# A change to a kernel

A Trainium2 kernel in raw Bass. Each change is traced through the code before it is run; then its result is given, and at the end why.

## The inputs

From the reference program:

~~~python
D_MODEL = 1024
BATCH = 1
SEQ = 512
DEPTH = 1
N_MEM = 256
XATTN_HEADS = 4
XATTN_HEAD_DIM = D_MODEL // XATTN_HEADS
D_FF = 2816
GLA_HEADS = 4
GLA_DK = 64
GLA_DV = 128
GLA_KEY_W = GLA_HEADS * GLA_DK
GLA_VAL_W = GLA_HEADS * GLA_DV
GATE_RANK = 16
GATE_TAU = 16.0
CHUNK = 64
CONV_W = 512
CONV_K = 3
D_MIX = GLA_VAL_W + CONV_W
EPS = 1e-6
IN_SPLITS = (GLA_KEY_W, GLA_KEY_W, GLA_VAL_W, GLA_VAL_W, GATE_RANK, GATE_RANK,
             CONV_W, CONV_W, CONV_W)
D_IN = sum(IN_SPLITS)
DEPTH_2 = 2
Q_BLOCK = 128
ROPE_THETA = 500000.0
ROPE_FRACTION = 4
NORM_EPS = 1e-6
N_MIXERS = 2
DIFF_HEAD_DIM = 64
DIFF_HEADS = D_MODEL // (2 * DIFF_HEAD_DIM)
DIFF_V_DIM = 2 * DIFF_HEAD_DIM
DSA_HEAD_DIM = 64
DSA_HEADS = D_MODEL // DSA_HEAD_DIM
DSA_Q_RANK = D_MODEL // 4
IDX_HEADS = 8
IDX_DIM = 64
TOPK_MAX = 256
D_FF_2 = 4 * D_MODEL
N_DIFF_LAYERS = (DEPTH_2 + 1) // 2
N_DSA_LAYERS = DEPTH_2 // 2
_drawn_inputs = setup_inputs
def setup_inputs(seed=0):
    out = dict(first_inputs(seed))
    for name, value in second_inputs(seed + 1).items():
        if name != "x":
            out[name + "_2"] = value
    return out
def setup_inputs(seed=0):
    import zlib
    import numpy as np
    out = dict(_drawn_inputs(seed))
    spreads = {}
    factors = {'ffn1_norm': 3.234,
     'gla_norm': 5.326,
     'conv_b': 3.649,
     'xattn_norm': 8.0,
     'mem_norm': 6.105,
     'ffn2_norm': 5.36,
     'diff_q_norm_2': 4.326,
     'diff_k_norm_2': 4.337,
     'diff_lam_k1_2': 5.726,
     'diff_subln_2': 3.516,
     'dsa_cq_norm_2': 7.414,
     'dsa_q_norm_2': 8.0,
     'dsa_k_norm_2': 8.0}
    for name, (base, spread) in spreads.items():
        noise = np.random.default_rng([zlib.crc32(name.encode()), seed]).standard_normal(out[name].shape)
        drawn = base * np.exp(spread * noise) if base else spread * noise
        out[name] = __import__('jax').numpy.asarray(drawn.astype(out[name].dtype))
    for name, factor in factors.items():
        out[name] = (out[name] * factor).astype(out[name].dtype)
    return out
~~~

## The kernel

This version passes the check below. Parts that the changes do not touch are left out, as marked.

~~~python
from collections import namedtuple
from contextlib import ExitStack
import numpy as np
import concourse.bass as bass
from concourse import mybir
F32 = mybir.dt.float32
F32R = mybir.dt.float32r
I32 = mybir.dt.int32
ACT = mybir.ActivationFunctionType
ALU = mybir.AluOpType
AX_X = mybir.AxisListType.X
ts, ds = bass.ts, bass.ds
P = 128
S = 512
D = 1024
KT = D // P
ST = S // P
NMEM = 256
MT = NMEM // P
BLK = 16 * P
FF1, FF2 = 2816, 4096
EPS = 1e-6
NEG = -1.0e30
GONE = -3.0e38
# ... lines 25 to 31 stand in the diff
SH, IH, TOPK = 16, 8, 128
ROT = 8
# ... lines 34 to 55 left out
    def __init__(self, name, swiglu, tiles, scale, entry, gain, half=0):
        self.name, self.swiglu, self.tiles, self.scale = name, swiglu, tiles, scale
        self.entry, self.gain, self.half = entry, gain, half
        self.up_blocks = tiles if swiglu else tiles // 2
        self.down_blocks = tiles // 2
# ... lines 61 to 64 left out
MLP = [Pass("mlp", False, FF2 // P // 2, 1.0, 5 + 2 * (i // 2), ("norm_mlp_2", 8 * (i // 2)), i) for i in range(4)]
# ... lines 66 to 70 left out
def plan(stop):
    at, b, tile, upd, down = {}, 0, 0, 1, 0
    stages = [SWIGLU1, ("mix", MIX_BLOCKS), ("x", X_BLOCKS), SWIGLU2, "final", ("diff", DIFF_BLOCKS),
              MLP[0], MLP[1], ("dsa", DSA_BLOCKS), MLP[2], MLP[3]]
    for n, st in enumerate(stages[:stop]):
        if isinstance(st, Pass):
# ... lines 77 to 81 left out
            upd, down = upd + 1, down + KT - 1
# ... lines 83 to 93 left out
def row_banks(diff_b):
    banks, n = [], 0
    for g in range(6):
        for st in range(ST):
# ... lines 98 to 106 left out
def dsa_bank_full(b, group, st):
    last = {G_CQ: b + 2, G_K0: b + 5, G_IQ: b + 4, G_Q1: b + 6, G_K1: b + 8, G_V0: b + 10, G_V1: b + 12}
# ... lines 109 to 123 left out
        self.eng, self.sem, self.n = eng, sem, 0
# ... lines 125 to 127 left out
    def link(self, ins):
        self.done(ins)
        self.eng.wait_ge(self.sem, self.n)
    def wait(self):
        self.eng.wait_ge(self.sem, self.n)
NBUF = 3
def two_blocks(nc, dram, out, stop=11):
    stages, at, nblocks, nupd = plan(stop)
    bank_ends = row_banks(at["diff"][0] if "diff" in at else 0)
    K = 1024
    XT, HH, HL, ARENA, RAW, WHI = 0, 16 * K, 32 * K, 48 * K, 136 * K, 160 * K
    SG, SQ, RSTD, T1, CONST = 184 * K, 192 * K, 196 * K, 198 * K, 202 * K
    ctx = ExitStack()
    with ctx:
        def put(name, shape, offset, dt=F32):
            return nc.alloc_sbuf_tensor_at(name, shape, dt, offset=offset + 2 * K)
        def arena(name, shape, kb, dt=F32):
            return put(name, shape, ARENA + kb * K, dt)
        def sem(name):
            return ctx.enter_context(nc.semaphore(name))
# ... lines 148 to 154 left out
        xT = put("xT", [P, KT, S], XT)
        hh = put("hh", [P, KT, S], HH, F32R)
        hl = put("hl", [P, KT, S], HL, F32R)
        raw = [put(f"raw{i}", [P, BLK], RAW + 8 * K * i) for i in range(NBUF)]
        wlo = [put(f"wlo{i}", [P, BLK], RAW + 8 * K * i, F32R) for i in range(NBUF)]
        whi = [put(f"whi{i}", [P, BLK], WHI + 8 * K * i, F32R) for i in range(NBUF)]
        sg = put("sg", [P, 4, S], SG)
        sq = put("sq", [P, 2, S], SQ)
        rstd = put("rstd", [P, S], RSTD)
        t1 = put("t1", [P, 2, S], T1)
        ident = const("ident", [P, P])
        ones = const("ones", [P, P])
# ... lines 167 to 182 left out
        c_rs = const("c_rs", [P, 4, 32])
        c_w = const("c_w", [P, 4, 32])
        c_u = const("c_u", [P, 32])
# ... lines 186 to 192 left out
        gh = arena("gh", [P, 22, S], 0, F32R)
        gl = arena("gl", [P, 22, S], 44, F32R)
# ... lines 195 to 205 stand in the diff
        m_g = arena("m_g", [P, 2, 2, S], 32)
        m_b = arena("m_b", [P, 2, 2, S], 40)
        m_state = arena("m_state", [P, 2, 2, NCH, GDV], 32)
# ... lines 209 to 217 left out
        m_lo = arena("m_lo", [P, KT, S], 48, F32R)
# ... lines 219 to 225 stand in the diff
        x_kT = arena("x_kT", [P, KT, NMEM], 16)
        x_v = arena("x_v", [P, MT, D], 24)
# ... lines 228 to 260 left out
        c_o = put("c_o", [P, 2, S], SG)
        o_h = arena("o_h", [P, KT, S], 16, F32R)
        o_l = arena("o_l", [P, KT, S], 32, F32R)
# ... lines 264 to 269 stand in the diff
        s_lo = sem("s_lo")
        s_used = sem("s_used")
# ... lines 272 to 275 left out
        s_x = sem("s_x")
        s_mvar = sem("s_mvar")
# ... lines 278 to 281 left out
        s_el = sem("s_el")
# ... lines 283 to 291 left out
        s_gl = sem("s_gl")
# ... lines 293 to 306 stand in the diff
        s_mz = sem("s_mz")
# ... lines 308 to 328 left out
        s_mo = sem("s_mo")
# ... lines 330 to 335 stand in the diff
        s_mfin = sem("s_mfin")
# ... lines 337 to 414 left out
        def width(b):
            d = b - at["dsa"][0] if "dsa" in at else -1
            return {0: 4 * 328, 1: 4 * 328, 3: BLK // 2}.get(d, BLK)
        def transfers(b):
# ... lines 419 to 424 stand in the diff
            return sum(lo_pieces(i) for i in range(b))
# ... lines 426 to 448 left out
        def up_src(w, c0=0):
            v = cols_of(w)
            return lambda i: v[:, :, ds(c0 + i * 256, 256)]
# ... lines 452 to 457 left out
        wdram = {n: dram[n][0] for n in (
# ... lines 459 to 463 left out
        def _(sp):
            def load(b, src):
                if b >= NBUF:
                    sp.wait_ge(s_used, b - NBUF + 1)
                n = int(np.prod(src.shape[1:]))
                dst = raw[b % NBUF][:, 0:n].rearrange("p (k n) -> p k n", n=src.shape[-1])
                sp.dma_start(dst, src).then_inc(s_raw[b % NBUF], 16)
            def load_parts(b, srcs):
                sp.wait_ge(s_used, b - NBUF + 1)
# ... lines 473 to 475 left out
                for src in srcs:
                    sp.dma_start(dst[:, :, c0:c0 + src.shape[-1]], src).then_inc(s_raw[b % NBUF], 16)
# ... lines 478 to 485 left out
            def parameters():
                for name, rows in list(PARAM_ROWS.items())[1:]:
# ... lines 488 to 492 left out
                    sp.dma_start(prow[at0:at0 + rows, :], v).then_inc(s_in, 16)
                sp.dma_start(posi[:, :], dram["positions_2"][0].rearrange("(t p) -> p t", p=P),
                             allow_slow_non_contiguous=True).then_inc(s_in2, 16)
                for name, n in ROWP.items():
                    sp.dma_start(rowp[:, ROWP_AT[name]:ROWP_AT[name] + n],
                                 dram[name][0:1, :].broadcast_to([P, n])).then_inc(s_in2, 16)
                sp.wait_ge(s_vconst, NVC)
# ... lines 500 to 516 stand in the diff
                            load(3, up_src(u)(1))
                            b = stream(4, [up_src(g, 512), up_src(u, 512)], stage.iters - 2)
                        else:
                            b = stream(b, [up_src(g), up_src(u)], stage.iters)
                        down, k0 = wdram[stage.name + "_w_down"], 0
                    else:
                        layer, part = stage.half // 2, stage.half % 2
                        up = dram["mlp_w1_2"][layer]
                        b = stream(b, pairs(up_src(up, part * FF2 // 2)), stage.iters)
                        down, k0 = dram["mlp_w2_2"][layer], part * stage.tiles
# ... lines 527 to 564 left out
                else:
# ... lines 566 to 576 left out
                    wo = wdram["dsa_w_out_2"]
                    for k in range(2):
                        for c0 in (0, 512):
                            load(b, wide_src(wo, c0)(k))
# ... lines 581 to 591 stand in the diff
            nc.gpsimd.memset(ones[:, :], 1.0).then_inc(s_pl, 1)
            nc.gpsimd.memset(carry[:, :], 1.0).then_inc(s_pl, 1)
# ... lines 594 to 610 left out
            nc.gpsimd.memset(carry[:, 0:S:CH], 0.0).then_inc(s_const, 1)
            cut = [0]
# ... lines 613 to 620 stand in the diff
                    cut[0] += 1
            def square_sum(e, b):
                for t in range(1, KT):
# ... lines 624 to 628 left out
                    first = sg[:, 0, :] if t == 1 else sq[:, 0, :]
                    nc.gpsimd.tensor_tensor(sq[:, 0, :], first, sg[:, t % 4, :], ALU.add).then_inc(s_eacc, 1)
            def x_sums(b):
                o, e = b - OUT_BLOCKS, E_X
                def add(t):
# ... lines 634 to 636 left out
                    first = sg[:, 0, :] if t == 1 else sq[:, 0, :]
                    nc.gpsimd.tensor_tensor(sq[:, 0, :], first, sg[:, t % 4, :], ALU.add).then_inc(s_eacc, 1)
# ... lines 639 to 688 left out
            def head_scaled(h):
# ... lines 690 to 695 left out
                nc.gpsimd.tensor_scalar(u, u, 1.5, None, ALU.add).then_inc(s_dny, 1)
# ... lines 697 to 711 left out
            for stage in stages:
# ... lines 713 to 718 left out
                if isinstance(stage, Pass) and stage.half % 2 == 0:
                    split_to(stage.b + 1 if stage.b else 0)
                    square_sum(stage.entry, stage.b)
                elif stage == ("dsa", DSA_BLOCKS):
                    dsa(at["dsa"][0])
            split_to(nblocks - 1)
# ... lines 725 to 731 stand in the diff
                    act.wait_ge(s_raw[i], landed(made[0]))
                    nc.scalar.activation(whi[i][:, 0:width(made[0])], raw[i][:, 0:width(made[0])], ACT.Copy)\
                        .then_inc(s_hi, 1)
                    made[0] += 1
            def prep_part(b, q):
                assert made[0] == b
                i = b % NBUF
                if q == 0:
                    act.wait_ge(s_raw[i], landed(b))
                r = nc.scalar.activation(whi[i][:, ts(q, 512)], raw[i][:, ts(q, 512)], ACT.Copy)
                if q == 3:
                    r.then_inc(s_hi, 1)
                    made[0] += 1
            def copy(dst, src, s, scale=1.0):
                nc.scalar.activation(dst, src, ACT.Copy, scale=scale).then_inc(s, 1)
            def rsqrt(dst, w, s):
                ac.link(nc.scalar.activation(dst, w, ACT.Ln, scale=-2.0))
# ... lines 749 to 756 stand in the diff
                    nc.scalar.activation(hh[:, t, :], xT[:, t, :], ACT.Copy, scale=entry_gain(p, t))\
                        .then_inc(s_eh, 1)
                    if p.entry == E_DIFF:
                        nc.scalar.activation(a_xsq[:, t, :], xT[:, t, :], ACT.Square).then_inc(s_esq, 1)
                    else:
                        if t >= 4:
                            act.wait_ge(s_eacc, acc_at(p.entry) + max(t - 4, 1))
                        nc.scalar.activation(sg[:, t % 4, :], xT[:, t, :], ACT.Square).then_inc(s_esq, 1)
            def ffn(p):
                prep_to(p.b + 1 if p.b else 0)
                if p.half % 2 == 0:
# ... lines 768 to 770 left out
                    act.wait_ge(s_ehalf, p.entry + 1)
# ... lines 772 to 811 left out
            def mix(b, upd):
# ... lines 813 to 827 left out
                half = 0.5 / 16.0
# ... lines 829 to 843 left out
                for n in range(4):
# ... lines 845 to 847 left out
                    nc.scalar.activation(m_r[:, n, :], ps[:, 2 + n, :], ACT.Silu).then_inc(s_mr, 1)
# ... lines 849 to 864 left out
                for h in range(GH):
                    act.wait_ge(s_mo, h + 1)
                    if h >= 2:
# ... lines 868 to 877 stand in the diff
                    nc.scalar.activation(m_hi[:, k, :], src, ACT.Copy).then_inc(s_mhi, 1)
            def xattn(b, upd):
                o = b - OUT_BLOCKS
                at_block = {what: b + n + 1 for n, what in enumerate(X_ORDER)}
                def memory_high(t):
                    act.wait_ge(s_xmT, t // 2 * 2 + 2)
                    nc.scalar.activation(x_mh[:, t, :], ps[:, 6 + t % 4 // 2, ts(t % 2, NMEM)], ACT.Copy,
                                         scale=col("mem_norm", t)).then_inc(s_xmh, 1)
                def x_tile(t):
                    act.wait_ge(s_x, 8 * (upd - 1) + t + 1)
# ... lines 888 to 891 left out
                    nc.scalar.activation(sg[:, t % 4, :], xT[:, t, :], ACT.Square).then_inc(s_esq, 1)
# ... lines 893 to 963 left out
            def row_bank(k, dst, sqr=True):
                act.wait_ge(*row_bank_ready(k))
                scale = dr[:, 4 + k % 4:5 + k % 4]
# ... lines 967 to 1015 left out
                def squares(h):
                    act.wait_ge(s_dor, h + 1)
                    if h:
                        act.wait_ge(s_doss, h)
                    nc.scalar.activation(d_osq[:, :], d_o[:, h % 2, :], ACT.Square).then_inc(s_dosq, 1)
# ... lines 1021 to 1173 left out
            def row_rstd2(g):
                act.wait_ge(s_rvar, 7 + g)
                rsqrt(c_rs[:, g, :], c_w[:, g, :], s_rrs2)
            for stage in stages:
                if isinstance(stage, Pass):
# ... lines 1179 to 1187 stand in the diff
                nc.tensor.matmul(dst, w_hi, x_hi, start=start, stop=False)
                nc.tensor.matmul(dst, w_hi, x_lo, start=False, stop=False)
# ... lines 1190 to 1200 stand in the diff
                        pe.wait_ge(*ready(k))
                    for j in range(2):
                        c = slice(k * 256 + j * P, k * 256 + (j + 1) * P)
                        r = mm3(ps[:, banks[j], 0:n], whi[w][:, c], wlo[w][:, c], xh[:, k, 0:n], xl[:, k, 0:n],
                                k == 0, k == KT - 1)
                r.then_inc(s_used, 1)
            def down_part(p, d, banks, last):
# ... lines 1208 to 1213 stand in the diff
                    if last and n < KT - 1:
                        r.then_inc(s_down, 1)
                return r
            def down(p):
                b = p.b + p.up_blocks
# ... lines 1219 to 1227 left out
                for d in range(2, p.down_blocks):
                    use(b + d)
                    down_part(p, d, range(KT), d == p.down_blocks - 1).then_inc(s_used, 1)
            def square_total(p):
# ... lines 1232 to 1242 stand in the diff
                        pe.wait_ge(s_sg, before + 2)
# ... lines 1244 to 1250 stand in the diff
                        pe.wait_ge(s_gl, before + p.step)
                    if r == 1 and p.half % 2 == 0:
                        pe.wait_ge(s_ehalf, p.entry + 1)
# ... lines 1254 to 1260 stand in the diff
                            .then_inc(s_tr0, 1)
                down(p)
            def out_part(b, j, ready, xh, xl, k0=0, k1=KT, order=range(KT)):
                use(b + j)
                w = (b + j) % NBUF
                for i in range(k0, k1):
                    k = order[i]
                    if j == 0:
                        pe.wait_ge(ready[0], ready[1] + i)
                    for n in range(2):
# ... lines 1271 to 1273 left out
                        if i == KT - 1:
                            r.then_inc((s_down, s_used)[n], 1)
            pe.wait_ge(s_const, 1)
            pe.wait_ge(s_in0, 16)
            nc.tensor.transpose(ps[:, 7, 0:8], prow0[:, :], ident[0:8, 0:8]).then_inc(s_tr0, 1)
# ... lines 1279 to 1286 left out
            def mix(b, upd):
                x0, wz, wq = 8 * (upd - 1), b % NBUF, (b + 1) % NBUF
# ... lines 1289 to 1306 left out
                def gates():
# ... lines 1308 to 1313 left out
                def turn_keys():
# ... lines 1315 to 1322 left out
                def chunk_sums(d):
                    pe.wait_ge(s_mktc, 4)
                    if d:
                        pe.wait_ge(s_mst, 14)
                    for j in range(2):
                        for n in range(NCH):
                            rows = slice(CH * (n % 2), CH * (n % 2) + CH)
                            for h in range(2):
                                r = nc.tensor.matmul(
                                    ps[CH * h:CH * h + CH, (0, 1, 6, 7)[2 * j + n % 2], ts(n // 2, GDV)],
                                    m_kst_row[rows, d, j, n // 2, CH * h:CH * h + CH],
                                    m_v[rows, n // 2, ts(2 * j + h, GDV)], start=True, stop=True)
                        r.then_inc(s_mds, 1)
                def products(h):
# ... lines 1337 to 1340 left out
                    rows = slice(CH * (h % 2), CH * (h % 2) + CH)
                    for d in range(2):
                        for st in range(ST):
                            r = nc.tensor.matmul(ps[:, (0, 1, 6, 7)[2 * (h % 2) + d], ts(st, P)],
# ... lines 1345 to 1357 stand in the diff
                    r.then_inc(s_used, 1)
                pe.wait_ge(s_mqk, 2)
                up_block(b + 5, (2, 3), hh, hl, S)
# ... lines 1361 to 1370 stand in the diff
                up_block(b + 9, (2, 3), hh, hl, S)
# ... lines 1372 to 1374 left out
                up_block(b + 10, (4, 5), hh, hl, S)
# ... lines 1376 to 1384 stand in the diff
                                         start=st == 0, stop=False, skip_group_check=True)
                    for d in range(2):
                        for n in (range(1, NCH), range(NCH - 1))[d]:
                            r = nc.tensor.matmul(ps[:, bank, ts(n, CH)], m_state[rows, d, h // 2, n, :],
# ... lines 1389 to 1401 stand in the diff
                            c = t % 2 * NMEM + m * P
                            r = nc.tensor.transpose(ps[:, 6 + t % 4 // 2, c:c + P], x_mrow[:, m, ts(t, P)],
                                                    ident[:, :])
                        r.then_inc(s_xmT, 1)
                out_part(b + MIX_BLOCKS, 0, (s_mfin, 1), m_hi, m_lo, order=MIX_OUT)
# ... lines 1407 to 1414 left out
            def xattn(b, upd):
                x0 = 8 * (upd - 1)
# ... lines 1417 to 1555 left out
                def squares(st, k):
                    row, part = divmod(4 * st + k, 2)
                    for t in range(4 * part, 4 * part + 4):
                        r = nc.tensor.matmul(ps[:, 7, 2 * row:2 * row + 2], a_xsq[:, t, ts(row, P)], gsq[:, t, :],
                                             start=t == 0, stop=t == KT - 1)
                    if row == ST - 1 and part:
                        r.then_inc(s_ess, 1)
# ... lines 1563 to 1697 left out
            def dsa(b, upd):
# ... lines 1699 to 1813 left out
                def scores(p):
# ... lines 1815 to 1817 left out
                    for a in range(2):
                        rows = slice(64 * a, 64 * a + 64)
# ... lines 1820 to 1884 left out
                for p in range(32):
# ... lines 1886 to 1894 left out
                    f, part = divmod(p - 2, 4)
# ... lines 1896 to 1902 left out
                pe.wait_ge(s_x, 8 * upd + 8)
# ... lines 1904 to 1907 left out
                for n in range(4):
                    out_tile(b + 14, n, (7,), n).then_inc(s_used if n == 3 else s_down, 1)
# ... lines 1910 to 1912 left out
                use(b + 15)
                for n in range(4, 8):
                    out_tile(b + 15, n, range(4, 8), n).then_inc(s_used if n == 7 else s_down, 1)
            for stage in stages:
                if isinstance(stage, Pass):
# ... lines 1918 to 1930 stand in the diff
            dv = Chain(dve, s_dv)
            def split_lo(dst, src, hi, s):
                V.tensor_tensor(dst, src, hi.bitcast(F32), ALU.subtract).then_inc(s, 1)
            def half(w, ss, n, s):
                V.tensor_scalar(w, ss, -0.5 / n, -0.5 * EPS, ALU.mult, ALU.add).then_inc(s, 1)
            def refine(y, w, u):
                dv.link(V.tensor_tensor(u, y, y, ALU.mult))
                dv.link(V.tensor_tensor(w, w, u, ALU.mult))
                dv.link(V.scalar_tensor_tensor(out=y, in0=w, scalar=1.5, in1=y, op0=ALU.add, op1=ALU.mult))
            def update_tile(n, down, b_last, out, scale=1.0):
                if out in ("diff", "dsa"):
                    dve.wait_ge(*((s_used, b_last + n // 4) if n % 4 == 3 else (s_down, down + n - n // 4 + 1)))
                elif out:
                    dve.wait_ge(*((s_used, b_last - 3 + n // 2 + 1) if n % 2 else (s_down, down + n // 2 + 1)))
                else:
# ... lines 1946 to 1951 stand in the diff
            def entry(p, tile):
                def lo(t):
                    dve.wait_ge(s_eh, 8 * p.entry + t + 1)
                    V.scalar_tensor_tensor(out=hl[:, t, :], in0=xT[:, t, :], scalar=entry_gain(p, t),
                                           in1=hh[:, t, :].bitcast(F32), op0=ALU.mult, op1=ALU.subtract)\
                        .then_inc(s_el, 1)
# ... lines 1958 to 1962 left out
            def entry_factor(p):
                dve.wait_ge(s_ess, p.entry + 1)
                half(t1[:, 0, :], ps[:, 7, :], D, s_ehalf)
                dve.wait_ge(s_erstd, p.entry + 1)
                refine(rstd[:, :], t1[:, 0, :], t1[:, 1, :])
            def ffn(p):
                for r in range(p.iters):
                    bank, k0 = 4 * (r % 2), p.step * r
                    if p.swiglu:
# ... lines 1972 to 1984 left out
                        for n in range(2):
                            dve.wait_ge(s_gh, p.tile + k0 + n + 1)
# ... lines 1987 to 1992 stand in the diff
                                                       in1=rstd[:, :], op0=ALU.max, op1=ALU.mult).then_inc(s_v, 1)
                            for n in range(2 * j, 2 * j + 2):
                                dve.wait_ge(s_gh, p.tile + k0 + n + 1)
                                split_lo(gl[:, k0 + n, :], ps[:, bank + n, :], gh[:, k0 + n, :], s_gl)
# ... lines 1997 to 2038 left out
            def mix(b, upd, tile):
# ... lines 2040 to 2130 left out
                def masked(h):
# ... lines 2132 to 2140 left out
                    V.tensor_tensor(m_att[:, h, :], m_att[:, h, :], t1[:, 0, :], ALU.add).then_inc(s_matc, 1)
# ... lines 2142 to 2148 left out
                def convolved(t):
                    w = [col("conv_w", 4 * i + t) for i in range(3)]
                    c, u = m_conv[:, t, :], m_u[:, t, :]
                    dve.wait_ge(s_mu, t + 1)
                    dv.link(V.tensor_scalar(c, u, w[1], col("conv_b", t), ALU.mult, ALU.add))
                    dv.link(V.scalar_tensor_tensor(out=c[:, 1:S], in0=u[:, 0:S - 1], scalar=w[0], in1=c[:, 1:S],
                                                   op0=ALU.mult, op1=ALU.add))
                    V.scalar_tensor_tensor(out=c[:, 0:S - 1], in0=u[:, 1:S], scalar=w[2], in1=c[:, 0:S - 1],
                                           op0=ALU.mult, op1=ALU.add).then_inc(s_mconv, 1)
# ... lines 2158 to 2161 left out
                convolved(1)
                masked(2)
                masked(3)
                gated(1)
# ... lines 2166 to 2181 stand in the diff
                    src = m_r[:, k, :] if k < GH else m_u[:, k - GH, :]
                    split_lo(m_lo[:, k, :], src, m_hi[:, k, :], s_mfin)
# ... lines 2184 to 2192 stand in the diff
                        dve.wait_ge(s_mcr, t + 1)
                        V.tensor_tensor(m_u[:, t, :], m_conv[:, t, :], ps[:, 2 + t, :], ALU.mult).then_inc(s_mn, 1)
# ... lines 2195 to 2197 left out
            def xattn(b, upd, tile):
                def low(t):
                    dve.wait_ge(s_eh, 8 * E_X + t + 1)
                    V.scalar_tensor_tensor(out=hl[:, t, :], in0=xT[:, t, :], scalar=col("xattn_norm", t),
                                           in1=hh[:, t, :].bitcast(F32), op0=ALU.mult, op1=ALU.subtract)\
                        .then_inc(s_el, 1)
# ... lines 2204 to 2234 left out
                def max_(h):
                    dve.wait_ge(s_xs, h + 1)
                    bank = 6 - 2 * (h % 2)
                    banks = ps[:, bank:bank + 2, :].rearrange("p b (q m) -> p (b q) m", m=NMEM)
# ... lines 2239 to 2523 left out
            for stage in stages:
                if isinstance(stage, Pass):
# ... lines 2526 to 2534 left out
                    last, p = stage.b + stage.up_blocks + stage.down_blocks - 1, stage
# ... lines 2536 to 2547 left out
                b, upd, dn = at[name]
                if name in ("mix", "x"):
                    {"mix": mix, "x": xattn}[name](b, upd, tile)
                else:
# ... lines 2552 to 2562 stand in the diff
    from concourse.bass_utils import run_bass_kernel_spmd
    nc = bacc.Bacc("TRN2", target_bir_lowering=False, num_devices=1, dynamic_dma_scratch_size=1024)
    arrays, dram = {}, {}
    for name in inputs:
        a = np.ascontiguousarray(inputs[name])
        arrays["in_" + name] = a
        dram[name] = nc.dram_tensor("in_" + name, a.shape, mybir.dt.from_np(a.dtype), kind="ExternalInput").ap()
# ... lines 2570 to 2572 left out
~~~

## The check

Each version is built for the chip and then run in the instruction-level simulator with its race detector on. The run must end, and the outputs must be finite and agree with the reference within bounds. A version can fail by a data race, a semaphore race, a deadlock, NaN or inf, wrong values, a read of memory that it has not written, or a refusal by the build. The simulator fills memory that was never written with NaN and refuses most reads of bytes that still belong to an earlier tile.

## Change 1, to the kernel above

~~~diff
--- before.py
+++ after.py
@@ -25,7 +25,7 @@
 LN_SET, SILU_SET = "natural_log_exp_and_others", "silu_and_others"
 SIGMOID_SET = "sigmoid_and_others"
 GH, GDK, GDV, CH = 4, 64, 128, 64
-MIX_OUT = (4, 5, 0, 1, 2, 3, 6, 7)
+MIX_OUT = (4, 5, 6, 7, 0, 1, 2, 3)
 NCH = S // CH
 Q0, K0, V0, R0, Z0, BG0, CG0, XV0 = 0, 256, 512, 1024, 1536, 1568, 2080, 2592
 ZW = 32
@@ -195,11 +195,12 @@
         xrows = arena("xrows", [P, ST, D], 0)
         prow = arena("prow", [NPARAM - 8, P], 16)
         prow0 = arena("prow0", [8, P], 17)
-        orows = arena("orows", [P, ST, D], 0)
+        res012 = arena("res012", [P, ST - 1, D], 32)
+        res3 = arena("res3", [P, 1, D], 76)
         m_qT = arena("m_qT", [P, 2, S], 0)
         m_kT = arena("m_kT", [P, 2, S], 4)
         m_kst_row = arena("m_kst_row", [P, 2, 2, ST, P], 0)
-        m_half = arena("m_half", [P, 4, S], 72)
+        m_diag = arena("m_diag", [P, 4, S], 72)
         m_v = arena("m_v", [P, ST, S], 8)
         m_r = arena("m_r", [P, 4, S], 16)
         m_u = arena("m_u", [P, 4, S], 24)
@@ -219,7 +220,6 @@
         m_z = put("m_z", [P, S], SG)
         m_dech = put("m_dech", [P, 2, 2, NCH], SG + 2 * K)
         m_dec = put("m_dec", [P, 2, 2, NCH], SG + 3 * K)
-        m_rstd = put("m_rstd", [P, 4, S], SG)
         x_mrow = arena("x_mrow", [P, MT, D], 80)
         x_mh = arena("x_mh", [P, KT, NMEM], 0, F32R)
         x_ml = arena("x_ml", [P, KT, NMEM], 8, F32R)
@@ -264,6 +264,8 @@
         ps = ctx.enter_context(nc.psum_tensor("ps", [P, 8, S], F32))
         s_in = sem("s_in")
         s_in0 = sem("s_in0")
+        s_rawa = sem("s_rawa")
+        s_hi0 = sem("s_hi0")
         s_xin = [sem("s_xin0"), sem("s_xin1")]
         s_raw = [sem("s_raw0"), sem("s_raw1"), sem("s_raw2")]
         s_hi = sem("s_hi")
@@ -293,14 +295,14 @@
         s_down = sem("s_down")
         s_ac = sem("s_ac")
         s_dv = sem("s_dv")
-        s_ot = sem("s_ot")
+        s_resT = sem("s_resT")
+        s_res = sem("s_res")
         s_orow = sem("s_orow")
         s_out = sem("s_out")
         s_lam = sem("s_lam")
         s_lam2 = sem("s_lam2")
         s_in2 = sem("s_in2")
         s_pl = sem("s_pl")
-        s_orow_v = sem("s_orow_v")
         s_memrow = sem("s_memrow")
         s_ang = sem("s_ang")
         s_rope = sem("s_rope")
@@ -330,6 +332,9 @@
         s_mosq = sem("s_mosq")
         s_mss = sem("s_mss")
         s_mrstd = sem("s_mrstd")
+        s_mny = sem("s_mny")
+        s_mdiag = sem("s_mdiag")
+        s_mrow = sem("s_mrow")
         s_mu = sem("s_mu")
         s_mn = sem("s_mn")
         s_mhi = sem("s_mhi")
@@ -419,6 +424,8 @@
             return 2 if "dsa" in at and b - at["dsa"][0] in (0, 1) else 1
         def landed(b):
             return 16 * sum(transfers(i) for i in range(b % NBUF, b + 1, NBUF))
+        def res_half(n):
+            return (res012[:, n // 2, :] if n < 6 else res3[:, 0, :])[:, ts(n % 2, 512)]
         def lo_pieces(b):
             return (width(b) + 511) // 512
         def lo_before(b):
@@ -500,17 +507,19 @@
                 sp.dma_start(gate_w[0:16, 0, :], dram["gate_fwd_w"][0]).then_inc(s_in2, 16)
                 sp.dma_start(gate_w[16:32, 1, :], dram["gate_bwd_w"][0]).then_inc(s_in2, 16)
             sp.dma_start(prow0[:, :], dram["ffn1_norm"].rearrange("a (r c) -> (a r) c", c=P)).then_inc(s_in0, 16)
+            first = up_src(wdram["ffn1_w_gate"])(0)
             for h in range(2):
                 sp.dma_start(xrows[:, :, ts(h, 512)],
                              dram["x"][0].rearrange("(t p) d -> p t d", p=P)[:, :, ts(h, 512)])\
                     .then_inc(s_xin[h], 16)
+                sp.dma_start(raw[0][:, ts(h, 1024)].rearrange("p (k n) -> p k n", n=256), first[:, 4 * h:4 * h + 4, :])\
+                    .then_inc((s_rawa, s_raw[0])[h], 16)
             b = 0
             for stage in stages:
                 if isinstance(stage, Pass):
                     if stage.swiglu:
                         g, u = wdram[stage.name + "_w_gate"], wdram[stage.name + "_w_up"]
                         if b == 0:
-                            load(0, up_src(g)(0))
                             load(1, up_src(u)(0))
                             load(2, up_src(g)(1))
                             parameters()
@@ -581,11 +590,10 @@
                             b += 1
             assert b == nblocks
             o_v = out[0].rearrange("(t p) d -> p t d", p=P)
-            for st in range(ST):
-                sp.wait_ge(s_orow, st + 1)
-                sp.wait_ge(s_orow_v, st + 1)
-                sp.dma_start(o_v[:, st, :], orows[:, st, :]).then_inc(s_out, 16)
-            sp.wait_ge(s_out, 16 * ST)
+            for n in range(2 * ST):
+                sp.wait_ge(s_orow, n + 1)
+                sp.dma_start(o_v[:, n // 2, ts(n % 2, 512)], res_half(n)).then_inc(s_out, 16)
+            sp.wait_ge(s_out, 16 * 2 * ST)
         @block.gpsimd
         def _(pool):
             nc.gpsimd.memset(ident[:, :], 0.0).then_inc(s_pl, 1)
@@ -613,8 +621,11 @@
             def split_to(b):
                 while cut[0] <= min(b, nblocks - 1):
                     i = cut[0] % NBUF
-                    pool.wait_ge(s_hi, cut[0] + 1)
+                    if cut[0]:
+                        pool.wait_ge(s_hi, cut[0])
                     for q in range(lo_pieces(cut[0])):
+                        if cut[0] == 0:
+                            pool.wait_ge(s_hi0, q + 1)
                         c = slice(512 * q, min(512 * q + 512, width(cut[0])))
                         nc.gpsimd.tensor_tensor(wlo[i][:, c], raw[i][:, c], whi[i][:, c].bitcast(F32),
                                                 ALU.subtract).then_inc(s_lo, 1)
@@ -725,7 +736,11 @@
         @block.scalar
         def _(act):
             ac = Chain(act, s_ac)
-            made = [0]
+            made = [1]
+            def first_block(h):
+                act.wait_ge((s_rawa, s_raw[0])[h], 16)
+                for q in (2 * h, 2 * h + 1):
+                    nc.scalar.activation(whi[0][:, ts(q, 512)], raw[0][:, ts(q, 512)], ACT.Copy).then_inc(s_hi0, 1)
             def prep_to(b):
                 while made[0] <= min(b, nblocks - 1):
                     i = made[0] % NBUF
@@ -749,8 +764,10 @@
                 nc.scalar.activation(dst, dst, ACT.Exp, scale=-0.5).then_inc(s, 1)
             def entry(p):
                 for t in range(KT):
-                    if t == 4:
-                        prep_to(p.b + 1)
+                    if t in (2, 4) and p.b == 0:
+                        first_block(t // 2 - 1)
+                    if t == 5 and p.b == 0:
+                        prep_to(1)
                     act.wait_ge(s_x, 8 * (p.upd - 1) + t + 1)
                     if t == 0 and p.b:
                         act.wait_ge(s_used, p.free)
@@ -868,10 +885,15 @@
                         act.wait_ge(s_mss, h - 1)
                     nc.scalar.activation(sq[:, h % 2, :], m_o[:, h, :], ACT.Square).then_inc(s_mosq, 1)
                 prep_to(b + 13)
+                act.wait_ge(s_mvar, 1)
+                rsqrt(c_rs[:, 0, 0:16], c_w[:, 0, 0:16], s_mrstd)
+                prep_to(b + 14)
+                act.wait_ge(s_mny, 1)
                 for h in range(GH):
-                    act.wait_ge(s_mvar, h + 1)
-                    rsqrt(m_rstd[:, h, :], m_half[:, h, :], s_mrstd)
-                prep_to(b + 14)
+                    for st in range(ST):
+                        r = nc.scalar.activation(m_diag[:, h, ts(st, P)], ident[:, :], ACT.Copy,
+                                                 scale=c_rs[:, 0, 4 * h + st:4 * h + st + 1])
+                    r.then_inc(s_mdiag, 1)
                 for i, k in enumerate(MIX_OUT):
                     act.wait_ge(s_mn, i + 1)
                     src = m_r[:, k, :] if k < GH else m_u[:, k - GH, :]
@@ -1179,9 +1201,6 @@
                     ffn(stage)
                 elif stage != "final":
                     {"mix": mix, "x": xattn, "diff": diff, "dsa": dsa}[stage[0]](*at[stage[0]][:2])
-            for k in range(1, 2 * ST, 2):
-                act.wait_ge(s_ot, k + 1)
-                copy(orows[:, k // 2, ts(k % 2, 512)], ps[:, k, :], s_orow)
         @block.tensor
         def _(pe):
             def mm3(dst, w_hi, w_lo, x_hi, x_lo, start, stop):
@@ -1190,11 +1209,11 @@
                 return nc.tensor.matmul(dst, w_lo, x_hi, start=False, stop=stop)
             def use(b, q=None):
                 pe.wait_ge(s_lo, lo_before(b) + (lo_pieces(b) if q is None else q + 1))
-            def up_block(b, banks, xh, xl, n, ready=None, between=None, at=4):
+            def up_block(b, banks, xh, xl, n, ready=None, between=None):
                 w = b % NBUF
                 for k in range(KT):
-                    if between is not None and k == at:
-                        between()
+                    if between is not None and k in between:
+                        between[k]()
                     if k % 2 == 0:
                         use(b, k // 2)
                     if ready is not None:
@@ -1208,6 +1227,11 @@
                 w = (p.b + p.up_blocks + d) % NBUF
                 for n in banks:
                     for k in range(2):
+                        if p is MLP[3]:
+                            c, rows = slice(k * D + n % 2 * S, k * D + n % 2 * S + S), ts(n // 2, P)
+                            r = mm3(ps[:, n, :], gh[:, 2 * d + k, rows], gl[:, 2 * d + k, rows], whi[w][:, c],
+                                    wlo[w][:, c], d == 0 and k == 0, last and k == 1)
+                            continue
                         c = slice(k * D + n * P, k * D + (n + 1) * P)
                         r = mm3(ps[:, n, :], whi[w][:, c], wlo[w][:, c], gh[:, 2 * d + k, :], gl[:, 2 * d + k, :],
                                 d == 0 and k == 0, last and k == 1)
@@ -1232,11 +1256,23 @@
                 pe.wait_ge(s_eacc, acc_at(p.entry) + 7)
                 pe.wait_ge(s_x, 8 * (p.upd - 1) + 8)
                 nc.tensor.matmul(ps[:, 7, :], ones[:, :], sq[:, 0, :], start=True, stop=True).then_inc(s_ess, 1)
+            def turn_residual(x0, part):
+                pe.wait_ge(s_x, x0 + 8)
+                if part:
+                    pe.wait_ge(s_res, 4)
+                for n in range(4 * part, 4 * part + 4):
+                    for t in range(4):
+                        r = nc.tensor.transpose(ps[:, 4 + n % 4, ts(t, P)], xT[:, 4 * (n % 2) + t, ts(n // 2, P)],
+                                                ident[:, :])
+                    r.then_inc(s_resT, 1)
             def ffn(p):
                 x0 = 8 * (p.upd - 1)
                 for r in range(p.iters):
                     bank, before = 4 * (r % 2), p.tile + p.step * (r - 2)
                     head = p.half % 2 == 0 and r == 0
+                    last_first = p is MLP[3] and r == 0
+                    if p is MLP[3] and r == 1:
+                        pe.wait_ge(s_res, 8)
                     if r < 2:
                         pe.wait_ge(s_x, x0 + bank + 2)
                     elif p.swiglu:
@@ -1244,7 +1280,8 @@
                     else:
                         pe.wait_ge(s_gl, before + 2)
                     up_block(p.b + 2 * r, (bank, bank + 1), hh, hl, S,
-                             (lambda k: (s_el, 8 * p.entry + k + 1)) if head else None)
+                             (lambda k: (s_el, 8 * p.entry + k + 1)) if head else None,
+                             between={4: lambda: turn_residual(x0, 0)} if last_first else None)
                     if r < 2:
                         pe.wait_ge(s_x, x0 + bank + 4)
                     else:
@@ -1254,7 +1291,8 @@
                         if p is SWIGLU1:
                             pe.wait_ge(s_par, 2)
                     up_block(p.b + 2 * r + 1, (bank + 2, bank + 3), hh, hl, S,
-                             between=(lambda: square_total(p)) if head else None, at=3 if p.b else 6)
+                             between={3 if p.b else 6: lambda: square_total(p)} if head else
+                             {3: lambda: turn_residual(x0, 1)} if last_first else None)
                     if p is SWIGLU1 and r == 0:
                         pe.wait_ge(s_in, 16 * (len(PARAM_ROWS) - 1))
                         nc.tensor.transpose(ps[:, 6, 0:NPARAM - 8], prow[:, :], ident[0:NPARAM - 8, 0:NPARAM - 8])\
@@ -1345,13 +1383,14 @@
                                                  m_kin[rows, d, h // 2, ts(st, P)],
                                                  m_qin[rows, d, h // 2, ts(st, P)], start=True, stop=True)
                     r.then_inc(s_matt, 1)
-                up_block(b + 2, (4, 5), hh, hl, S, between=gates)
+                up_block(b + 2, (4, 5), hh, hl, S, between={4: gates})
                 pe.wait_ge(s_mzg, 4)
                 for j in range(2):
-                    use(b + 3 + j)
                     w = (b + 3 + j) % NBUF
                     for st in range(ST):
                         for k in range(4):
+                            if st == 0:
+                                use(b + 3 + j, k)
                             kk = 4 * j + k
                             r = mm3(ps[:, (0, 1, 6, 7)[st], :], hh[:, kk, ts(st, P)], hl[:, kk, ts(st, P)],
                                     whi[w][:, ts(k, S)], wlo[w][:, ts(k, S)], kk == 0, kk == KT - 1)
@@ -1361,10 +1400,10 @@
                 pe.wait_ge(s_mqk, 4)
                 up_block(b + 6, (4, 5), hh, hl, S)
                 pe.wait_ge(s_mr, 2)
-                up_block(b + 7, (2, 3), hh, hl, S, between=turn_keys)
+                up_block(b + 7, (2, 3), hh, hl, S, between={4: turn_keys})
                 chunk_sums(0)
                 pe.wait_ge(s_mr, 4)
-                up_block(b + 8, (4, 5), hh, hl, S, between=lambda: chunk_sums(1))
+                up_block(b + 8, (4, 5), hh, hl, S, between={4: lambda: chunk_sums(1)})
                 products(0)
                 products(1)
                 pe.wait_ge(s_mc, 2)
@@ -1376,9 +1415,12 @@
                 pe.wait_ge(s_matc, 4)
                 def squares(h):
                     pe.wait_ge(s_mosq, h + 1)
-                    nc.tensor.matmul(ps[:, (0, 1, 6, 7)[h], :], ones[:, :], sq[:, h % 2, :],
-                                     start=True, stop=True).then_inc(s_mss, 1)
-                for h in range(GH):
+                    for st in range(ST):
+                        c = 2 * (4 * h + st)
+                        r = nc.tensor.matmul(ps[:, 0, c:c + 2], sq[:, h % 2, ts(st, P)], ones[:, 0:2],
+                                             start=True, stop=True)
+                    r.then_inc(s_mss, 1)
+                def head_out(h):
                     bank, rows = (0, 1, 6, 7)[h], slice(CH * (h % 2), CH * (h % 2) + CH)
                     for st in range(ST):
                         nc.tensor.matmul(ps[:, bank, ts(st, P)], m_v[:, st, ts(h, GDV)], m_att[:, h, ts(st, P)],
@@ -1389,13 +1431,20 @@
                                                  m_qin[rows, d, h // 2, ts(n, CH)], start=False,
                                                  stop=d == 1, skip_group_check=True)
                     r.then_inc(s_mot, 1)
-                    if h:
-                        squares(h - 1)
-                squares(3)
+                def both(f, h, g, i):
+                    return lambda: (f(h), g(i))
                 pe.wait_ge(s_mu, 2)
-                up_block(b + 11, (2, 3), hh, hl, S)
+                up_block(b + 11, (2, 3), hh, hl, S, between={0: lambda: head_out(0), 2: lambda: head_out(1),
+                                                             4: both(head_out, 2, squares, 0),
+                                                             6: both(head_out, 3, squares, 1)})
                 pe.wait_ge(s_mu, 4)
-                up_block(b + 12, (4, 5), hh, hl, S)
+                up_block(b + 12, (4, 5), hh, hl, S, between={1: lambda: squares(2), 2: lambda: squares(3)})
+                for h in range(GH):
+                    pe.wait_ge(s_mdiag, h + 1)
+                    if h == 2:
+                        pe.wait_ge(s_mn, 2)
+                    nc.tensor.matmul(ps[:, (6, 7, 2, 3)[h], :], ones[:, :], m_diag[:, h, :], start=True, stop=True)\
+                        .then_inc(s_mrow, 1)
                 def turn_memory(t0):
                     for t in range(t0, t0 + 4):
                         for m in range(MT):
@@ -1918,13 +1967,6 @@
                     ffn(stage)
                 elif stage != "final":
                     {"mix": mix, "x": xattn, "diff": diff, "dsa": dsa}[stage[0]](*at[stage[0]][:2])
-            for st in range(ST):
-                for half in range(2):
-                    for t in range(4):
-                        pe.wait_ge(s_x, 8 * (nupd - 1) + 4 * half + t + 1)
-                        r = nc.tensor.transpose(ps[:, 2 * st + half, ts(t, P)], xT[:, 4 * half + t, ts(st, P)],
-                                                ident[:, :])
-                    r.then_inc(s_ot, 1)
         @block.vector
         def _(dve):
             V = nc.vector
@@ -1946,6 +1988,10 @@
                     dve.wait_ge(*((s_used, b_last + 1) if n == KT - 1 else (s_down, down + n + 1)))
                 V.scalar_tensor_tensor(out=xT[:, n, :], in0=ps[:, n, :], scalar=scale, in1=xT[:, n, :],
                                        op0=ALU.mult, op1=ALU.add).then_inc(s_x, 1)
+            def residual(part):
+                for n in range(4 * part, 4 * part + 4):
+                    dve.wait_ge(s_resT, n + 1)
+                    V.tensor_copy(res_half(n), ps[:, 4 + n % 4, :]).then_inc(s_res, 1)
             def first_tile(n):
                 dve.wait_ge(s_tr0, n + 2)
                 V.tensor_copy(xT[:, n, :], ps[:, n, :]).then_inc(s_x, 1)
@@ -1987,6 +2033,8 @@
                             split_lo(gl[:, k0 + n, :], ps[:, bank + 2 + n, :], gh[:, k0 + n, :], s_gl)
                     else:
                         for j in range(2):
+                            if p is MLP[3] and r == 0:
+                                residual(j)
                             dve.wait_ge(s_used, p.b + 2 * r + j + 1)
                             for n in range(2 * j, 2 * j + 2):
                                 V.scalar_tensor_tensor(out=ps[:, bank + n, :], in0=ps[:, bank + n, :], scalar=0.0,
@@ -2166,16 +2214,20 @@
                 for h in range(GH):
                     dve.wait_ge(s_mot, h + 1)
                     V.tensor_copy(m_o[:, h, :], ps[:, (0, 1, 6, 7)[h], :]).then_inc(s_mo, 1)
-                convolved(2)
-                convolved(3)
+                    if h < 2:
+                        convolved(2 + h)
                 dve.wait_ge(s_mr, 4)
                 for h in range(GH):
                     dve.wait_ge(s_mo, h + 1)
                     dv.done(V.scalar_tensor_tensor(out=m_r[:, h, :], in0=m_o[:, h, :], scalar=col("gla_norm", h),
                                                    in1=m_r[:, h, :], op0=ALU.mult, op1=ALU.mult))
-                for h in range(GH):
-                    dve.wait_ge(s_mss, h + 1)
-                    half(m_half[:, h, :], ps[:, (0, 1, 6, 7)[h], :], GDV, s_mvar)
+                y, w, u = c_rs[:, 0, 0:16], c_w[:, 0, 0:16], c_u[:, 0:16]
+                dve.wait_ge(s_mss, GH)
+                half(w, ps[:, 0, 0:32:2], GDV, s_mvar)
+                dve.wait_ge(s_mrstd, 1)
+                dv.link(V.tensor_tensor(u, y, y, ALU.mult))
+                dv.link(V.tensor_tensor(w, w, u, ALU.mult))
+                V.scalar_tensor_tensor(out=y, in0=w, scalar=1.5, in1=y, op0=ALU.add, op1=ALU.mult).then_inc(s_mny, 1)
                 def lo(i):
                     k = MIX_OUT[i]
                     dve.wait_ge(s_mhi, i + 1)
@@ -2184,9 +2236,9 @@
                 dv.wait()
                 for i, k in enumerate(MIX_OUT):
                     if k < GH:
-                        dve.wait_ge(s_mrstd, k + 1)
-                        refine(m_rstd[:, k, :], m_half[:, k, :], t1[:, k % 2, :])
-                        V.tensor_tensor(m_r[:, k, :], m_r[:, k, :], m_rstd[:, k, :], ALU.mult).then_inc(s_mn, 1)
+                        dve.wait_ge(s_mrow, k + 1)
+                        V.tensor_tensor(m_r[:, k, :], m_r[:, k, :], ps[:, (6, 7, 2, 3)[k], :], ALU.mult)\
+                            .then_inc(s_mn, 1)
                     else:
                         t = k - GH
                         dve.wait_ge(s_used, b + 11 + t // 2 + 1)
@@ -2552,11 +2604,12 @@
                     {"diff": diff, "dsa": dsa}[name](b, upd, dn)
                 last = b + blocks + OUT_BLOCKS - 1
                 tile = lambda n, dn=dn, last=last, name=name: update_tile(n, dn, last, name)
-            for n in range(KT):
-                tile(n)
-            for k in range(0, 2 * ST, 2):
-                dve.wait_ge(s_ot, k + 1)
-                V.tensor_copy(orows[:, k // 2, 0:512], ps[:, k, :]).then_inc(s_orow_v, 1)
+            last = MLP[3].b + MLP[3].up_blocks + MLP[3].down_blocks
+            for n in range(2 * ST):
+                dve.wait_ge(*((s_used, last) if n == KT - 1 else (s_down, MLP[3].down + n + 1)))
+                dve.wait_ge(s_res, n + 1)
+                V.scalar_tensor_tensor(out=res_half(n), in0=ps[:, n, :], scalar=1.0, in1=res_half(n), op0=ALU.mult,
+                                       op1=ALU.add).then_inc(s_orow, 1)
 _OUT = "out_0_dram"
 def kernel(**inputs):
     import concourse.bacc as bacc
~~~

### Trace

1. The hunks in order:
- `MIX_OUT` becomes (4,5,6,7,0,1,2,3).
- `res012` (arena 32..44K), `res3` (76..80K) and `m_diag` (72..80K) come. `orows`, `m_half` and `m_rstd` go.
- Semaphores added: `s_rawa`, `s_hi0`, `s_resT`, `s_res`, `s_mny`, `s_mdiag`, `s_mrow`. Removed: `s_ot`, `s_orow_v`.
- `res_half(n)` is added.
- SP loads block 0 in two halves and stores eight result halves.
- Pool's `s_hi` count shifts by one, with `s_hi0` for block 0.
- ACT: `made = [1]`, `first_block`, `entry`, one mix rsqrt on [P,16], then diagonals. The final copies go.
- PE: `between` becomes a dict, MLP[3]'s down product is turned, `turn_residual` is added, and V0's `use` goes per quarter. Heads and squares move into blocks b+11 and b+12, row matmuls go to banks 6,7,2,3, and the final transposes go.
- DVE: `residual`, small refine, product from PSUM, new last update.

2. Block 0. SP writes `raw[0][:, 0:1024]` with `s_rawa` += 16 and columns 1024..2047 with `s_raw[0]` += 16. `landed(0)` stays 16 and `landed(3)` is 32, so block 3 counts right. ACT's `first_block(0)` runs at t=2 and `first_block(1)` at t=4, giving `s_hi0` 1..4. Pool at cut 0 waits `s_hi0` q+1 and skips `s_hi`. Block 1 is the first to increment `s_hi`, giving 1, and Pool waits for `cut[0]` = 1. In general block k gives k. `prep_part` also increments once per block. The count agrees.

3. Does this start lock up? Pool does all of `split_to(0)` before `square_sum`. ACT's first wait on `s_eacc` comes at t=4, after `first_block(1)`, so `s_hi0` = 4 is already on its way. At t=5 ACT makes block 1, and by then it has needed only `s_eacc` +1. For p.b nonzero the entry no longer prepares. `ffn` itself opens with `prep_to(p.b + 1 if p.b else 0)`, ahead of the `s_ehalf` wait. The call of `entry` is left out, as are lines 624 to 628 of Pool. The printed order is consistent and shows no cycle.

4. V0: `use(b + 3 + j, k)` at st=0 gates quarter k, and the matmul reads `ts(k, S)` of whi and wlo, exactly that 512-wide piece. Later st values reread pieces already waited for. Closed.

5. Heads in block b+11. Before it PE has `s_matc` 4 and `s_mu` 2. At k=0 head 0 goes to bank 0, at k=2 head 1 to bank 1, at k=4 head 2 to bank 6 with squares(0), and at k=6 head 3 to bank 7 with squares(1). The up sums sit in banks 2,3, so no `start` touches another open group. squares(0) overwrites bank 0: `s_mosq` 1 follows `s_mo` 1, which is DVE's copy out of bank 0. All four squares then write bank 0 in pairs c = 0..30, each `start=True, stop=True`. The Trainium skill says that a first matmul clears bits and not data, so earlier columns stay. DVE reads `0:32:2`, 16 values, after `s_mss` 4.

6. Can ACT and PE wait on each other here? ACT h=2 needs `s_mss` 1, from squares(0) inside b+11. ACT h=3 needs `s_mss` 2, also in b+11. Squares(2) and (3) sit in b+12 at k=1,2 and need `s_mosq` 3 and 4. Block b+12 could even be prepared in `prep_to(b + 13)`, because the loop before it asks only for b+11. Preparation of b+11 lies in lines 849 to 864, which are left out. DVE's `convolved(2)` and `(3)` between the copies want `s_mu` 3,4. `s_mu` 4 is also awaited by PE before b+12, and `gated(1)` stands before the copies. No printed line makes a cycle.

7. The rstd chain. `half` writes c_w with `s_mvar` 1. ACT gives c_rs with `s_mrstd` 1. DVE squares with a link, multiplies with a link, then writes y with `s_mny` 1. ACT scales `ident` by c_rs column 4h+st. The squares put head h, tokens of tile st at pair 4h+st, so the indices agree. `ones`^T times the diagonal gives rstd[token] in every partition. DVE's link waits cover the same-engine read after write, which the Trainium skill's VectorE page requires.

8. Row banks. h=0,1 use banks 6,7, where heads 2,3 were. `s_mdiag` follows DVE's copies through `s_mss` 4. h=2,3 use banks 2,3, which still hold b+11's sums. Those are read by DVE for k=4,5, the first two of `MIX_OUT`, and `pe.wait_ge(s_mn, 2)` closes it. The next writer of 6,7 is `turn_memory`, which has no wait inside. Does something order it? It is called after `out_part(..., 0, (s_mfin, 1), ...)`, whose i runs to 7 and waits `s_mfin` 8, after all products. Closed.

9. New order in SBUF. Tiles 6,7 of m_hi and m_lo are now written earlier, but only after m_conv 2,3 were read for i=2,3. All head matmuls are done by `s_used` b+12. `m_diag` takes the bytes that `m_half` held, live over the same span. m_hi's offset is left out. m_hi[4] was already written while all of `m_half` lived, and an 8-tile buffer with only tiles 6,7 in 72..80K would have to overlie m_lo, so a clash there is not indicated.

10. Residual. MLP tiles are 16: gh fills 0..32K and gl 44..76K, so 32..44K and 76..80K are free. `turn_residual(0)` at k=4 of the first block waits `s_x` x0+8, so the old down sums of banks 4..7 are read out. It writes banks 4..7 with rows n//2 and columns half n%2. DVE's `residual(0)` precedes its wait for `s_used`. Part 1 at k=3 of the second block waits `s_res` 4, and r=1 waits `s_res` 8 before writing bank 4. DVE's `residual(1)` stands before the wait on that second block, so it does not depend on that block's end.

11. Down of MLP[3]: stationary `gh[:, 2d+k, rows]` is [128 ff, 128 tokens], and moving `whi[w][:, k*D + 512*(n%2)...]` is 512 wide, one bank. The three products keep hi·hi, hi·lo, lo·hi. For n=5, tokens are tile 2 and columns 512..1023, the same as `res_half(5)` and `o_v[:, 2, 512:]`. `continue` leaves r set for the `s_down` increment. DVE waits `s_down` down+n+1 for n<7 and `s_used` b+up+down for n=7, equal to `b_last + 1` in `update_tile`. Each result has one `s_orow` increment, and SP waits n+1, then `s_out` 128.

12. Weighing: no printed line gives a fault. The riskiest new access is the row matmul into banks 2,3 under live sums, closed by `pe.wait_ge(s_mn, 2)`. Next is the reuse of banks 4..7 for the residual, closed by `s_x` x0+8, `s_res` 4 and `s_res` 8. Doubt remains only over left-out prepare lines and offsets. The forecast is that the version ends and agrees with the reference.

Verdict before the run: it passes the check (chance of passing: 83 in 100).

### Result

The version passed the check. It also gave the right result on a Trainium2 chip.

## Why change 1 passed

A near version failed with a data race:

~~~text
PsumBankConflict: PSUM bank conflict (core 0): DVE READ(ps) and the earlier PE WRITE(ps) both use PSUM bank 0, partitions 0-31, and nothing orders them: the earlier instruction is PE instruction #2431 and engine DVE is only synchronized with PE instructions through #2425.
Prior Instruction I-6805 :  PE Matmult out=[dt.float32@ps_set:[[4096, 128], [1, 512]]] in=[dt.float32r@m_hi_118_set+2048:[[4096, 128], [1, 512]], dt.float32r@wlo1_56_set+1024:[[2048, 128], [1, 128]]] start_tensor_calc=False stop_tensor_calc=False tile_size=(128, 128) tile_position=(0, 0) 
[cut]
~~~

From that version to this one:

~~~diff
--- before.py
+++ after.py
@@ -1442,5 +1442,7 @@
                 for h in range(GH):
                     pe.wait_ge(s_mdiag, h + 1)
-                    nc.tensor.matmul(ps[:, (0, 1, 6, 7)[h], :], ones[:, :], m_diag[:, h, :], start=True, stop=True)\
+                    if h == 2:
+                        pe.wait_ge(s_mn, 2)
+                    nc.tensor.matmul(ps[:, (6, 7, 2, 3)[h], :], ones[:, :], m_diag[:, h, :], start=True, stop=True)\
                         .then_inc(s_mrow, 1)
                 def turn_memory(t0):
@@ -2236,5 +2238,5 @@
                     if k < GH:
                         dve.wait_ge(s_mrow, k + 1)
-                        V.tensor_tensor(m_r[:, k, :], m_r[:, k, :], ps[:, (0, 1, 6, 7)[k], :], ALU.mult)\
+                        V.tensor_tensor(m_r[:, k, :], m_r[:, k, :], ps[:, (6, 7, 2, 3)[k], :], ALU.mult)\
                             .then_inc(s_mn, 1)
                     else:
~~~

The easiest place to break is the PSUM bank that holds a head's reciprocal root while the out projection has already begun. With the new `MIX_OUT`, `out_part` starts on tile 4 as soon as `s_mfin` reaches 1, but DVE multiplies heads 0 to 3 last, now straight from `ps`.

The near version put the rows in banks `(0, 1, 6, 7)[h]`. Its message names a PE write to bank 0 with `m_hi` at +2048, which is tile 4 of 512 columns, and `wlo1` at +1024, which is 4 * 256. That is `mm3`'s third product in the first trip of `out_part`. The DVE read is likely the multiply for k = 0. It waits only for `s_mrow` 1. DVE is synchronized through #2425, and #2431 lies six later, which fits three more row matmuls and one `mm3`.

The passing line is `ps[:, (6, 7, 2, 3)[h], :]`, matched in DVE's read. Banks 2 and 3 still hold the sums for k = 4 and 5, so `pe.wait_ge(s_mn, 2)` accompanies it. The trip to i = 7 waits for `s_mfin` 8, so all products precede what follows block j = 0. The deciding rule comes from the message and the PSUM page: two engines on one bank and quadrant must be ordered, whatever the address.

The trace in hindsight. The forecast was right. Step 8 decided it: it gives the banks, the wait for `s_mn` 2 and the wait for `s_mfin` 8. It did not ask which banks the first `out_part` fills while DVE still reads the rows, the very risk that the near version met; it looked only at `turn_memory`. No step states a falsehood.

Steps 3, 6 and 9 rested partly on left-out lines: Pool's order at entry, preparation of block b+11, and m_hi's offset. Step 8's place for the `turn_memory` call is also unprinted. The pass settles these for the simulator, and the correct chip result agrees.

To carry over. When a factor moves from SBUF into PSUM and its consumer runs late, list every bank that the next accumulation opens before that consumer's read, and check that the factor's bank is not among them and that its former contents were read.
